# A change to a kernel

A Trainium2 kernel in raw Bass. Each change is traced through the code before it is run; then its result is given, and at the end why.

## The inputs

From the reference program:

~~~python
D_MODEL = 1024
BATCH = 1
SEQ = 1024
DEPTH = 1
MIX_WIDTH = D_MODEL
SB_HEADS = 8
SB_HEAD_DIM = 64
SB_WIDTH = SB_HEADS * SB_HEAD_DIM
SB_SCALE = SB_HEAD_DIM ** -0.5
MLA_HEADS = 4
QK_NOPE = 128
QK_ROPE = 64
V_DIM = 128
Q_LORA = 256
KV_LORA = 128
MLA_WIDTH = MLA_HEADS * V_DIM
MLA_SCALE = (QK_NOPE + QK_ROPE) ** -0.5
ROPE_BASE = 10000.0
IN_COLS = 3 * SB_WIDTH + Q_LORA + KV_LORA + QK_ROPE
D_FF = 4 * D_MODEL
BLOCK_Q = 128
NORM_EPS = 1e-6
_first_inputs = first_inputs
_narrow_inputs = first_inputs
MEM_LEN = 256
BRANCH_WIDTH = 512
N_BRANCHES = 5
GDN_HEADS = 4
GDN_HEAD_DIM = 128
GDN_CONV = 4
GDN_CHUNK = 64
CONF_WIDTH = 31
SWA_Q_HEADS = 8
SWA_KV_HEADS = 2
SWA_HEAD_DIM = 64
WINDOW = 128
REL_BUCKETS = 32
REL_MAX_DIST = 128
LRU_BLOCKS = 8
LRU_BLOCK_W = BRANCH_WIDTH // LRU_BLOCKS
LRU_CONV = 4
LRU_C = 8.0
XATTN_HEADS = 4
XATTN_HEAD_DIM = BRANCH_WIDTH // XATTN_HEADS
IN_COLS_2 = sum(SPLIT_SIZES)
_first_inputs_2 = second_inputs
def setup_inputs(seed=0):
    out = dict(first_inputs(seed))
    for name, value in second_inputs(seed + 1).items():
        if name != "x":
            out[name + "_2"] = value
    return out
def setup_inputs(seed=0):
    import zlib
    import numpy as np
    out = dict(_drawn_inputs(seed))
    spreads = {}
    factors = {'g_pre_2': 3.256,
     'g_post_2': 6.338,
     'b_in_2': 7.649,
     'a_log_2': 3.627,
     'a_dt_bias_2': 2.75,
     'a_norm_g_2': 26.596,
     'b_dw_b_2': 2.77,
     'b_ln_g_2': 29.917,
     'b_ln_b_2': 32.864,
     'c_sinks_2': 200.0,
     'rel_bias_2': 200.0,
     'd_conv_b_2': 62.376,
     'd_w_a_2': 64.0,
     'd_b_a_2': 64.0,
     'd_w_x_2': 64.0,
     'd_b_x_2': 42.896,
     'd_lambda_2': 56.408,
     'g_mem_2': 4.809,
     'd_conv_w_2': 8.0}
    for name, (base, spread) in spreads.items():
        noise = np.random.default_rng([zlib.crc32(name.encode()), seed]).standard_normal(out[name].shape)
        drawn = base * np.exp(spread * noise) if base else spread * noise
        out[name] = __import__('jax').numpy.asarray(drawn.astype(out[name].dtype))
    for name, factor in factors.items():
        out[name] = (out[name] * factor).astype(out[name].dtype)
    return out
~~~

## The kernel

This version passes the check below. Parts that the changes do not touch are left out, as marked.

~~~python
from collections import namedtuple
from contextlib import ExitStack, contextmanager
from math import pi
import numpy as np
import concourse.bass as bass
from concourse import mybir
F32 = mybir.dt.float32
I32 = mybir.dt.int32
F32R = mybir.dt.float32r
ALU = mybir.AluOpType
ACT = mybir.ActivationFunctionType
AX = mybir.AxisListType
P = 128
S = 1024
NB = S // P
D = 1024
DC = D // P
# ... lines 18 to 93 left out
class Mem:
    def __init__(self, nc):
# ... lines 96 to 100 left out
        self.res = self.at("res", A_RES, F32, DC, S)
# ... lines 102 to 125 left out
    def take_split(self, name, *shape):
        n = int(np.prod(shape))
        self.top += -self.top % 8
        parts = [self.at(f"{name}_{part}", self.top + j * n, F32R, *shape) for j, part in enumerate(("hi", "lo"))]
# ... lines 130 to 157 left out
def load_phase(nc, m, d):
# ... lines 159 to 164 left out
    with phase(nc, "params_in", "x_in", "pos_in", "reduced", "sines", "signed", "tables_out") as (
            block, params_in, x_in, pos_in, reduced, sines, signed, tables_out):
        @block.sync
        def _(sp):
# ... lines 169 to 171 left out
            sp.dma_start(m.res, d["x"].rearrange("(k p) t -> p k t", p=P)).then_inc(x_in, 16)
# ... lines 173 to 175 left out
            sp.wait_ge(x_in, 16)
# ... lines 177 to 301 left out
def gemm_phase(nc, m, w, src, kc, tiles, finish, bias=None, func=None, out=None, dst=None, tile0=0, reload=None):
# ... lines 303 to 308 left out
    with phase(nc, "weights_a", "weights_b", "w_hi", "w_lo", "product_done", "evacuated", "squared", "x_hi", "x_lo",
               "stored_a", "stored_b", "reloaded") as (
            block, weights_a, weights_b, w_hi, w_lo, product_done, evacuated, squared, x_hi, x_lo, stored_a, stored_b,
            reloaded):
        landed = (weights_a, weights_b)
# ... lines 314 to 326 left out
        def _(sp):
            def load(i, s):
                if not start(i):
                    sp.wait_ge(w_lo, 2 * i + s - 1)
                sp.dma_start(raw[:, s].rearrange("p k f -> p (k f)"), w[2 * i + s]).then_inc(landed[s], 16)
# ... lines 332 to 358 left out
        def _(act):
            def high(i, s):
                act.wait_ge(landed[s], 16 * i + 16)
# ... lines 362 to 396 left out
def rows_phase(nc, m, src, kc, w, width, tiles, out=None, dst=None):
# ... lines 398 to 400 left out
    res = dst if out is None else m.take(tiles, width)
    with phase(nc, "weights_in", "w_hi", "w_lo", "rows_done", "rows_kept", "rows_out") as (
            block, weights_in, w_hi, w_lo, rows_done, rows_kept, rows_out):
        @block.sync
        def _(sp):
            sp.dma_start(wt, w).then_inc(weights_in, 16)
            if out is not None:
                sp.wait_ge(rows_kept, tiles)
                sp.dma_start(out.rearrange("i p f -> p i f"), res).then_inc(rows_out, 16)
# ... lines 410 to 434 left out
        def _(act):
# ... lines 436 to 439 left out
            for i in range(tiles):
                act.wait_ge(rows_done, i + 1)
                act.activation(res[:, i], m.ps[:, i % 4, 0:width], ACT.Copy).then_inc(rows_kept, 1)
SB_LIM = 30.0
def woven(*lanes):
    due = [[next(lane), n, lane] for n, lane in enumerate(lanes)]
    while due:
        turn = min(due, key=lambda entry: (entry[0], entry[1]))
        at = next(turn[2], None)
        if at is None:
            due.remove(turn)
        else:
            turn[0] = at
# ... lines 453 to 475 left out
def attention_phase(nc, m, d):
# ... lines 477 to 502 left out
    N = 32
# ... lines 504 to 509 left out
    with phase(nc, "staged_a", "staged_b", "q_scaled", "z_done", "low_done", "exp_done", "ln_done", "sp_ready",
# ... lines 511 to 522 left out
        def _(sp):
# ... lines 524 to 544 left out
            woven(stick(), latent())
        @block.tensor
        def _(pe):
# ... lines 548 to 673 left out
            woven(stick(), latent())
        @block.scalar
        def _(act):
# ... lines 677 to 755 left out
            woven(stick(), latent())
# ... lines 757 to 775 left out
        def _(dve):
            def stick():
                for u in range(U + 2):
# ... lines 779 to 787 left out
                    if u >= 2 and plan.ends(u - 2):
# ... lines 789 to 791 left out
                        dve.tensor_copy(m.res[:, i, g * HALF:(g + 1) * HALF], o_ps).then_inc(o_kept, 1)
# ... lines 793 to 799 left out
            def latent():
# ... lines 801 to 837 left out
                for t in range(T + 1):
# ... lines 839 to 845 left out
                    if t >= 1:
# ... lines 847 to 849 left out
                        dve.tensor_copy(m.res[:, 4 + w // NB, w % NB * P:(w % NB + 1) * P], l_ps[:, 0:P]).then_inc(l_kept, 1)
# ... lines 851 to 857 left out
            woven(stick(), latent())
# ... lines 859 to 927 left out
    def index(self, kind, tile, half=1):
# ... lines 929 to 952 left out
def mixer_phase(nc, m, d):
# ... lines 954 to 968 left out
    res, ga, gb, acc, u = m.take(3, S), m.take(S), m.take(S), m.take(S), m.take(S + wide_pad)
    ab, ab_raw, ab_w = m.take(NB, 8), m.take(DC, 8), m.take_split("ab", DC, 8)
    sx, se, sw, sw2, sacc, sea = (m.take(NB * 4 + 4) for _ in range(6))
    merged = m.res
# ... lines 973 to 1023 left out
    with phase(nc, "weights_a", "weights_b", "w_hi", "w_lo", "unit_done", "kept_act", "kept_dve", "zeroed", "short_chain",
# ... lines 1025 to 1042 left out
            block, weights_a, weights_b, w_hi, w_lo, unit_done, kept_act, kept_dve, zeroed, short_chain,
# ... lines 1044 to 1061 left out
        landed, stored = (weights_a, weights_b), (stored_a, stored_b, stored_c)
# ... lines 1063 to 1070 left out
        def _(sp):
            def weights():
                for n, (kind, j) in enumerate(st.slots):
                    yield pace(max(st.done_at[n - 2], 0)) if n >= 2 else -10.0 + n
                    if n >= 2:
                        sp.wait_ge(w_lo, n - 1)
                    to = raw[:, n % 2]
                    if kind == "in2":
                        sp.dma_start(to, d["w_in2"][j]).then_inc(landed[n % 2], 16)
                    elif kind == "gate":
                        sp.dma_start(to, d["w_gate"][j]).then_inc(landed[n % 2], 16)
                    elif kind == "br":
                        sp.dma_start(to, d["w_br"][j // DC, j % DC // 2]).then_inc(landed[n % 2], 16)
                    else:
                        sp.dma_start(to, d["w_out"][j]).then_inc(landed[n % 2], 16)
# ... lines 1086 to 1135 left out
            def windows():
                for w in range(U):
# ... lines 1138 to 1159 left out
                    cut = slice(n * P, (n + 1) * P) if n == 0 else slice((n - 1) * P, (n + 1) * P)
                    for half in range(2):
                        sp.dma_start(wk[64 * half:64 * half + 64, n % 2, :, 0:width],
                                     d["in2"][T_CK].rearrange("(a p) t -> p a t", a=2)[:, :, cut]).then_inc(wk_in[n % 2], 16)
                    sp.dma_start(wv[:, n % 2, 0:width], d["in2"][T_CV, :, cut]).then_inc(wk_in[n % 2], 16)
# ... lines 1165 to 1212 left out
            def residual():
                yield pace(st.n_merge + 4)
                sp.wait_ge(merged_lo, DC)
                sp.dma_start(m.res, d["res"].rearrange("k p t -> p k t")).then_inc(reloaded, 16)
                sp.wait_ge(reloaded, 16)
            woven(residual(), weights(), long_stores(), memory(), delta_in(), delta_out(), band(), windows(), windows_out(), lru(),
                  conformer(), branches())
        @block.tensor
        def _(pe):
            def gemm():
                for n, unit in enumerate(st.units):
                    s = None if unit.slot is None else unit.slot % 2
                    out = gp[st.bank(n)] if unit.kind != "ab" else gp[st.bank(n)][0:8]
                    for k in range(unit.kc):
# ... lines 1227 to 1244 left out
                        else:
                            cut = slice((unit.at + k) * P, (unit.at + k + 1) * P)
                            hi, lo = ws.hi[:, s, cut], ws.lo[:, s, cut]
# ... lines 1248 to 1406 left out
            def windows():
                for w in range(U + 1):
# ... lines 1409 to 1423 left out
                    if w < U:
# ... lines 1425 to 1437 left out
                        else:
                            pe.wait_ge(wq_in, 16 * (n + 1))
                            pe.wait_ge(wk_in[n % 2], 48 * (n // 2 + 1))
                            for t in range(2):
                                for half in range(2):
                                    part = slice(64 * half, 64 * half + 64)
                                    mm = pe.matmul(pb[half][:, t * MEM:t * MEM + width], wq[part, 0, 2 * g + t],
                                                   wk[part, n % 2, g, 0:width], start=True, stop=True)
# ... lines 1446 to 1496 left out
            woven(prepare(), inverse(), scan(), windows(), lru(), memory(), decay_rates(), conformer(), gemm())
        @block.scalar
        def _(act):
            run = Tables(act)
            def gemm():
                def high(n):
                    act.wait_ge(landed[n % 2], 16 * (n // 2) + 16)
# ... lines 1504 to 1512 left out
                for n, unit in enumerate(st.units):
# ... lines 1514 to 1520 left out
                    elif unit.kind == "in2":
# ... lines 1522 to 1536 left out
                        else:
# ... lines 1538 to 1540 left out
                            run(halves(res[:, q % 3])[h], ps, ACT.Identity, bias=shift).then_inc(kept_act, 1)
                            if h == 1:
                                act.wait_ge(kept_act, st.kept_by_act(n + 1))
                                act.dma_start(d["in2"][j], res[:, q % 3]).then_inc(stored[q % 3], 16)
# ... lines 1545 to 1562 left out
            def convolved():
                for q in range(N_CONV):
# ... lines 1565 to 1567 left out
                    if j < T_DX:
                        run(res[:, q % 3], res[:, q % 3], ACT.Silu).then_inc(silu_done, 1)
                        act.wait_ge(silu_done, j + 1)
                    act.dma_start(d["in2"][j], res[:, q % 3]).then_inc(stored[q % 3], 16)
# ... lines 1572 to 1759 left out
            woven(prepare(), inverse(), scan(), windows(), lru(), memory(), decay_rates(), rates(), conformer(), convolved(),
# ... lines 1761 to 1769 left out
        def _(dve):
            def short_convs():
# ... lines 1772 to 1775 left out
                for q in range(N_CONV):
# ... lines 1777 to 1781 left out
                    for k in range(CONVK):
                        yield pace(st.index("in2", j) + 1) + 1.0 + 1.8 * k
                        xs, to = x[:, q % 2], res[:, q % 3]
# ... lines 1785 to 1985 left out
            def windows():
                for w in range(U + 2):
# ... lines 1988 to 1998 left out
                    if 1 <= w <= U:
# ... lines 2000 to 2012 left out
                        part = sc[:, r, :, 0:width]
                        dve.tensor_tensor(part, part, ri[:, r].unsqueeze(2).to_broadcast([P, 4, width]), ALU.mult).then_inc(p_scaled, 1)
# ... lines 2015 to 2063 left out
                        dve.wait_ge(y_hi, q + 1)
                        dve.tensor_tensor(y.lo[:, k], raw_y[:, q % 4], y.hi[:, k].bitcast(F32), ALU.subtract).then_inc(y_lo, 1)
            def products():
                for n, unit in enumerate(st.units):
                    if unit.kind != "br":
                        continue
                    yield pace(n + 1) + 0.2
                    b, t, h = unit.tile // DC, unit.tile % DC, unit.half
                    gate, to = halves(sg[:, t % 2])[h], halves(merged[:, t])[h]
                    gated = st.index("gate", unit.tile, h)
                    if n == st.n_in2 + 4:
                        for r in range(3):
                            dve.wait_ge(stored[r], 16 * ((len(held) + 2 - r) // 3))
                    dve.wait_ge(*kept(gated))
                    dve.wait_ge(unit_done, n + 1)
                    if b == BRANCHES[0]:
                        dve.tensor_tensor(to, gate, gp[st.bank(n)], ALU.mult).then_inc(kept_dve, 1)
                    else:
                        dve.tensor_tensor(gate, gate, gp[st.bank(n)], ALU.mult).then_inc(kept_dve, 1)
                        dve.wait_ge(*kept(n))
                        dve.tensor_tensor(to, to, gate, ALU.add).then_inc(added, 1)
            def merged_split():
                for k in range(DC):
                    yield merged_due(k) + 1.2
                    dve.wait_ge(merged_hi, k + 1)
                    dve.tensor_tensor(m.split.lo[:, k], merged[:, k], m.split.hi[:, k].bitcast(F32), ALU.subtract).then_inc(merged_lo, 1)
            woven(prepare(), inverse(), scan(), windows(), band(), lru(), memory(), decay_rates(), conformer(), short_convs(),
                  branches(), products(), merged_split(), long_convs())
A_Y = A_WORK + 6 * S
A_T = A_Y + 2 * DC * S
FeedUnit = namedtuple("FeedUnit", "kind tile half slot")
class Feed:
    def __init__(self):
        self.slots, self.units = [], []
        self.passes("o", 0)
        for part in range(FF_PARTS):
            base = part * DC
            if part == 0:
                self.slots += [("up", 0), ("up", 1)]
                s = len(self.slots) - 2
                self.units += [FeedUnit("up", t, h, s + t) for h in range(2) for t in range(2)]
            for j in range(2 if part == 0 else 0, DC):
                self.both("up", base + j)
            if part < FF_PARTS - 1:
                for j in range(DC):
                    self.both("down", base + j)
            else:
                self.passes("down", base)
        self.done_at = {u.slot: n + 1 for n, u in enumerate(self.units)}
    def passes(self, kind, base):
        for h in range(2):
            for j in range(DC):
                self.slots.append((kind, base + j))
                self.units.append(FeedUnit(kind, base + j, h, len(self.slots) - 1))
    def both(self, kind, tile):
        self.slots.append((kind, tile))
        self.units += [FeedUnit(kind, tile, h, len(self.slots) - 1) for h in range(2)]
    def index(self, kind, tile, half):
        return next(n for n, u in enumerate(self.units) if (u.kind, u.tile, u.half) == (kind, tile, half))
    def ups(self, n):
        return sum(u.kind == "up" for u in self.units[:n])
    def adds(self, n):
        return n - self.ups(n)
def feed_phase(nc, m, d, ao):
    st = Feed()
    N, RING, TICK = len(st.units), 6, 5.5
    m.clear(top=A_WORK)
    raw, ws = m.take(2, S), m.take_split("w", 2, S)
    hidden = Split(m.at("hidden_hi", A_Y, F32R, DC, S), m.at("hidden_lo", A_Y + DC * S, F32R, DC, S))
    square = m.at("hidden_plain", A_Y + DC * S, F32, DC, S)
    xn = m.split
    plain = m.at("normed_plain", A_SPLIT + DC * S, F32, DC, S)
    m.clear(top=A_T)
    tmp, sq, total = m.take(2, HALF), m.take(2, HALF), m.take(2, HALF)
    gains = m.take(DC)
    res = m.res
    free = m.at("free", A_SPLIT, F32, DC, S)
    sum_a = [total[:, 0], halves(free[:, 6])[1]]
    sum_b = [total[:, 1], halves(free[:, 7])[1]]
    root, both_roots = total[:, 0], total[:, 1]
# ... lines 2144 to 2149 stand in the diff
        return st.adds(st.index(kind, tile, half) + 1)
    def hidden_by(tile, half):
        return st.ups(st.index("up", tile, half) + 1)
    def sum_of(n):
        h, j = n // DC, n % DC
        return h * (DC - 1) + max(j, 1)
    with phase(nc, "weights_a", "weights_b", "w_hi", "w_lo", "unit_done", "relu_done", "squared", "h_hi", "h_lo", "added",
               "x_first", "x_second", "mlp_squared", "mlp_added", "mlp_summed", "mlp_logged", "mlp_rooted", "mlp_scaled",
               "mlp_hi", "lo_even", "lo_odd", "gains_ready", "fin_squared", "pre_squared", "fin_added", "pre_added",
               "sums_done", "fin_logged", "fin_inverse", "fin_rooted", "pre_sum", "pre_logged", "pre_rooted", "roots_ready",
               "u_scaled", "u_hi", "u_even", "u_odd", "res_ready", "spilled") as (
            block, weights_a, weights_b, w_hi, w_lo, unit_done, relu_done, squared, h_hi, h_lo, added,
            x_first, x_second, mlp_squared, mlp_added, mlp_summed, mlp_logged, mlp_rooted, mlp_scaled,
            mlp_hi, lo_even, lo_odd, gains_ready, fin_squared, pre_squared, fin_added, pre_added,
            sums_done, fin_logged, fin_inverse, fin_rooted, pre_sum, pre_logged, pre_rooted, roots_ready,
            u_scaled, u_hi, u_even, u_odd, res_ready, spilled):
        landed, x_in = (weights_a, weights_b), (x_first, x_second)
        def slot_due(n):
            return TICK * st.done_at[n - 2] if n >= 2 else -4.0 + n
        @block.sync
        def _(sp):
            def weights():
                for n, (kind, j) in enumerate(st.slots):
                    yield slot_due(n) - 6.0
                    if n >= 2:
                        sp.wait_ge(w_lo, n - 1)
                    if kind == "o":
                        source = d["w_o"][j]
                    elif kind == "up":
                        source = d["w_mlp"][j // DC * 2 * DC + j % DC]
                    else:
                        source = d["w_mlp"][j // DC * 2 * DC + DC + j % DC]
# ... lines 2182 to 2197 stand in the diff
                sp.wait_ge(spilled, 128)
            woven(weights(), residual(), spill())
        @block.tensor
        def _(pe):
            def units():
                for n, (kind, j, h, slot) in enumerate(st.units):
                    source = {"o": ao, "up": xn, "down": hidden}[kind]
                    bank = m.ps[:, n % RING]
                    for kk in range(DC):
                        yield TICK * (n + kk / DC)
                        if kk == 0:
                            pe.wait_ge(w_lo, slot + 1)
                            if n >= RING:
                                if st.units[n - RING].kind == "up":
                                    pe.wait_ge(relu_done, st.ups(n - RING + 1))
                                else:
                                    pe.wait_ge(added, st.adds(n - RING + 1))
                        if kind == "up" and j == 0:
                            if kk % 2:
                                pe.wait_ge(lo_odd, 4 * h + kk // 2 + 1)
                            else:
                                pe.wait_ge(lo_even, 4 * h + kk // 2 + 1)
                        if kind == "down" and j % DC == 0:
                            pe.wait_ge(h_lo, hidden_by(j + kk, h))
                        cut = slice(kk * P, (kk + 1) * P)
                        hi, lo = ws.hi[:, slot % 2, cut], ws.lo[:, slot % 2, cut]
                        xh, xl = halves(source.hi[:, kk])[h], halves(source.lo[:, kk])[h]
                        pe.matmul(bank, hi, xh, start=kk == 0, stop=False)
                        pe.matmul(bank, hi, xl, start=False, stop=False)
                        mm = pe.matmul(bank, lo, xh, start=False, stop=kk == DC - 1)
# ... lines 2228 to 2241 stand in the diff
                        pe.wait_ge(fin_logged, 1)
# ... lines 2243 to 2248 stand in the diff
        @block.scalar
        def _(act):
            act.preload_act_table_set(LN_EXP)
            def weights():
                for n in range(len(st.slots)):
                    yield slot_due(n) + 0.1
                    act.wait_ge(landed[n % 2], 16 * (n // 2) + 16)
                    if n >= 2:
                        act.wait_ge(unit_done, st.done_at[n - 2])
                    act.activation(ws.hi[:, n % 2], raw[:, n % 2], ACT.Copy).then_inc(w_hi, 1)
            def hidden_units():
                for n, (kind, j, h, _) in enumerate(st.units):
                    if kind != "up":
                        continue
                    u = st.ups(n)
                    yield TICK * (n + 1) + 0.0
                    act.wait_ge(unit_done, n + 1)
                    if u >= 2:
                        act.wait_ge(squared, u - 1)
                    act.activation(tmp[:, u % 2], m.ps[:, n % RING], ACT.Relu).then_inc(relu_done, 1)
# ... lines 2269 to 2275 stand in the diff
                        n = h * DC + j
                        act.wait_ge(added, added_by("o", j, h))
# ... lines 2278 to 2284 stand in the diff
                    act.activation(total[:, h], total[:, h], ACT.Exp, scale=-0.5).then_inc(mlp_rooted, 1)
                    for j in range(DC):
# ... lines 2287 to 2293 stand in the diff
                        n = h * DC + j
                        act.wait_ge(added, added_by("down", last_down + j, h))
                        if n >= 2:
                            act.wait_ge(fin_added, sum_of(n - 2))
                        act.activation(sq[:, j % 2], halves(res[:, j])[h], ACT.Square).then_inc(fin_squared, 1)
# ... lines 2299 to 2305 stand in the diff
                        act.wait_ge(u_scaled, DC)
                    act.activation(root, a_ps, ACT.Ln, bias=m.c(C_EPS, 1), scale=1.0 / D).then_inc(fin_logged, 1)
                    act.wait_ge(fin_logged, h + 1)
                    if h == 0:
                        act.wait_ge(sums_done, 2)
# ... lines 2311 to 2326 stand in the diff
                for n in range(len(st.slots)):
                    yield slot_due(n) + 1.3
                    pool.wait_ge(w_hi, n + 1)
                    pool.tensor_tensor(ws.lo[:, n % 2], raw[:, n % 2], ws.hi[:, n % 2].bitcast(F32), ALU.subtract).then_inc(w_lo, 1)
            def low():
                for h in range(2):
                    for j in range(1, DC, 2):
                        yield o_end[h] + 6.7 + 1.1 * j
                        pool.wait_ge(mlp_hi, h * DC + j + 1)
                        pool.tensor_tensor(halves(xn.lo[:, j])[h], halves(plain[:, j])[h], halves(xn.hi[:, j])[h].bitcast(F32),
# ... lines 2337 to 2343 stand in the diff
            woven(low(), weights())
        @block.vector
        def _(dve):
            dve.tensor_tensor(gains, m.p("final_g", 0, 8), m.p("pre_g", 0, 8), ALU.mult).then_inc(gains_ready, 1)
            def adds():
                for n, (kind, j, h, _) in enumerate(st.units):
                    if kind == "up":
# ... lines 2351 to 2358 stand in the diff
                for n, (kind, j, h, _) in enumerate(st.units):
                    if kind != "up":
                        continue
                    u = st.ups(n)
                    part = halves(square[:, j % DC])[h]
                    yield TICK * (n + 1) + 0.9
                    dve.wait_ge(relu_done, u + 1)
                    dve.tensor_tensor(part, tmp[:, u % 2], tmp[:, u % 2], ALU.mult).then_inc(squared, 1)
                    yield TICK * (n + 1) + 2.4
# ... lines 2368 to 2374 stand in the diff
                        dve.wait_ge(mlp_squared, h * DC + j + 1)
# ... lines 2376 to 2381 stand in the diff
                            dve.wait_ge(mlp_rooted, h + 1)
                        dve.scalar_tensor_tensor(halves(plain[:, j])[h], halves(res[:, j])[h], m.p("mlp_g", j), total[:, h],
                                                 ALU.mult, ALU.mult).then_inc(mlp_scaled, 1)
                        if j % 2:
# ... lines 2386 to 2392 stand in the diff
                        n = h * DC + j
                        if n == 1:
                            dve.wait_ge(mlp_scaled, 2 * DC)
                        dve.wait_ge(fin_squared, n + 1)
                        if j >= 2:
                            dve.wait_ge(fin_added, h * (DC - 1) + j - 1)
                        dve.tensor_tensor(sum_a[h], sq[:, 0] if j == 1 else sum_a[h], sq[:, j % 2], ALU.add).then_inc(fin_added, 1)
                        dve.wait_ge(pre_squared, n + 1)
# ... lines 2401 to 2419 stand in the diff
                            dve.wait_ge(u_hi, h * DC + j)
# ... lines 2421 to 2431 stand in the diff
    norm_phase(nc, m, m.act, m.act, m.p("post_g", 0, 8), DC, (m.take(2, S), m.take(S)), residual=m.res, out=d["out"])
SCRATCH = {
    "rope": (2, P, S), "in1": (13, P, S), "v_sb": (NB, P, BW), "k_rope": (ROPE, S), "q_rope": (2 * P, S),
    "mla_q": (MLA_H, P, S), "mla_k": (MLA_H, P, S), "mla_v": (NB, P, BW),
"in2": (N_IN2, P, S), "band": (8, P, 384), "res": (DC, P, S), "mem_k": (BT, P, MEM), "mem_v": (MEM // P, P, BW), "y": (NBR * BT, P, S),
}
def first_block(nc, m, d):
    load_phase(nc, m, d)
    m.clear(top=A_WORK)
    norm_phase(nc, m, m.res, m.split, m.p("attn_g", 0, 8), DC, (m.take(2, S), m.take(S)))
    m.clear(top=A_WORK)
    gemm_phase(nc, m, d["w_in1"], m.split, DC, 13, "store", out=d["in1"])
    m.clear(top=A_WORK)
    rows_phase(nc, m, m.split, DC, d["w_v1"], BW, NB, d["v_sb"])
    attention_phase(nc, m, d)
    m.clear(top=A_WORK, end=A_Y)
    scratch = (m.take(2, S), m.take(S))
    ao = Split(m.at("attended_hi", A_Y, F32R, DC, S), m.at("attended_lo", A_Y + DC * S, F32R, DC, S))
    norm_phase(nc, m, m.res[:, 0:4], ao[:, 0:4], m.p("sb_g", 0, 4), 4, scratch)
    norm_phase(nc, m, m.res[:, 4:8], ao[:, 4:8], m.p("mla_g", 0, 4), 4, scratch)
    feed_phase(nc, m, d, ao)
def program(nc, d):
    for name, shape in SCRATCH.items():
        d[name] = nc.dram_tensor("scratch_" + name, shape, F32).ap()
    m = Mem(nc)
    first_block(nc, m, d)
    second_block(nc, m, d)
def layout(inp):
    g = {k: np.asarray(v) for k, v in inp.items()}
    def tiles(w):
        k, n = w.shape
        return np.ascontiguousarray(w.reshape(k // P, P, n // P, P).transpose(2, 1, 0, 3).reshape(n // P, P, k))
    def rows(w):
        k, n = w.shape
        return np.ascontiguousarray(w.reshape(k // P, P, n).transpose(1, 0, 2))
    def cols(v):
        return v.reshape(-1, P).T
    def swap(w):
        k, n = w.shape
        return w.reshape(k, n // ROPE, 2, ROPE // 2)[:, :, ::-1].reshape(k, n)
    w_in, w_qb, w_kvb = g["w_in"][0], g["w_q_b"][0], g["w_kv_b"][0]
    kr = w_in[:, 1920:1984]
    qb = w_qb.reshape(Q_LORA, MLA_H, NOPE + ROPE)
    qr = qb[:, :, NOPE:].reshape(Q_LORA, MLA_H * ROPE)
    kvb = w_kvb.reshape(KV_LORA, MLA_H, 2 * P)
    out = {
        "x": np.ascontiguousarray(g["x"][0].T),
        "positions": g["positions"],
        "w_in1": tiles(np.concatenate([w_in[:, 0:1024], w_in[:, 1536:1920], kr, kr, swap(kr), swap(kr)], 1)),
        "w_v1": rows(w_in[:, 1024:1536]),
        "w_qn": tiles(qb[:, :, :NOPE].reshape(Q_LORA, -1)),
        "w_qr": tiles(np.concatenate([qr, swap(qr)], 1)),
        "w_kn": tiles(kvb[:, :, :P].reshape(KV_LORA, -1)),
        "w_vm": rows(np.ascontiguousarray(kvb[:, :, P:]).reshape(KV_LORA, -1)),
        "w_o": tiles(g["w_o"][0]),
        "w_mlp": np.concatenate([tiles(part) for up_down in zip(np.split(g["w_up"][0], FF_PARTS, axis=1),
                                                                np.split(g["w_down"][0], FF_PARTS, axis=0))
                                 for part in up_down]),
    }
    w2, b2 = g["w_in_2"][0], g["b_in_2"][0]
    off = np.cumsum([0, 1536, 512, 4, 4, 1024, 512, 512, 256, 512, 512, 512, 512, 512, 5120])
    (qkv, az, be, al, glu, bz, cq, ckv, cz, dx, dz, eq, ez, gate) = [(off[n], off[n + 1]) for n in range(14)]
    def pick(a):
        halves_of = [a[..., lo:lo + BW].reshape(a.shape[:-1] + (BT, P)) for lo in (glu[0], glu[0] + BW)]
        pairs = np.stack(halves_of, -2).reshape(a.shape[:-1] + (2 * BW,))
        part = [a[..., qkv[0]:qkv[1]], a[..., dx[0]:dx[1]], pairs]
        part += [a[..., lo:hi] for lo, hi in (cq, ckv, eq, az, bz, cz, dz, ez)]
        return np.concatenate(part, -1)
    wbr = g["w_br_2"][0]
    def diagonal(w):
        t = np.zeros((BT, P, P), w.dtype)
        for n in range(BT):
            t[n, :64, :64] = w[2 * n]
            t[n, 64:, 64:] = w[2 * n + 1]
        return np.ascontiguousarray(t.transpose(1, 0, 2))
    def taps(w):
        k, c = w.shape
        return w.T.reshape(c // P, P, k).transpose(1, 0, 2).reshape(P, -1)
    def spread(v):
        return np.broadcast_to(v.reshape(1, -1), (P, v.size))
# ... lines 2512 to 2553 left out
~~~

## The check

Each version is built for the chip and then run in the instruction-level simulator with its race detector on. The run must end, and the outputs must be finite and agree with the reference within bounds. A version can fail by a data race, a semaphore race, a deadlock, NaN or inf, wrong values, a read of memory that it has not written, or a refusal by the build. The simulator fills memory that was never written with NaN and refuses most reads of bytes that still belong to an earlier tile.

## Change 1, to the kernel above

~~~diff
--- before.py
+++ after.py
@@ -2144,6 +2144,7 @@
     n_ps, a_ps, b_ps = m.ps[:, 6], m.ps[:, 6], m.ps[:, 7]
     first_up = st.index("up", 0, 0)
     last_down = (FF_PARTS - 1) * DC
+    calm = (2.2, 1.1)
     o_end = [TICK * (DC * (h + 1)) for h in range(2)]
     d_end = [TICK * (st.index("down", last_down + DC - 1, h) + 1) for h in range(2)]
     def added_by(kind, tile, half):
@@ -2182,16 +2183,15 @@
                     sp.dma_start(raw[:, n % 2], source).then_inc(landed[n % 2], 16)
             def residual():
                 for h in range(2):
-                    yield -2.0 + 30.0 * h
                     cut = slice(h * HALF, (h + 1) * HALF)
-                    for part in range(2):
-                        sp.dma_start(res[:, 4 * part:4 * part + 4, cut],
-                                     d["x"][4 * part * P:4 * (part + 1) * P, cut].rearrange("(k p) t -> p k t", p=P)).then_inc(x_in[h], 16)
+                    for j in range(DC):
+                        yield TICK * (h * DC + j) - 7.5
+                        sp.dma_start(res[:, j, cut], d["x"][j * P:(j + 1) * P, cut]).then_inc(x_in[h], 16)
             def spill():
                 for h in range(2):
                     cut = slice(h * HALF, (h + 1) * HALF)
                     for part in range(4):
-                        yield d_end[h] + 24.0 + 1.4 * part
+                        yield d_end[h] + 14.0 + calm[h] * (DC + 1.2 * part)
                         sp.wait_ge(res_ready, DC * h + 2 * part + 2)
                         sp.dma_start(d["res"][2 * part:2 * part + 2, :, cut].rearrange("k p t -> p k t"),
                                      res[:, 2 * part:2 * part + 2, cut]).then_inc(spilled, 16)
@@ -2228,14 +2228,14 @@
                     mm.then_inc(unit_done, 1)
             def mlp_norm():
                 for h in range(2):
-                    yield o_end[h] + (6.0 if h == 0 else 3.0)
+                    yield o_end[h] + 3.0
                     pe.wait_ge(mlp_added, (DC - 1) * (h + 1))
                     if h:
                         pe.wait_ge(mlp_logged, 1)
                     pe.matmul(n_ps, m.c(C_ONE), total[:, h], start=True, stop=True).then_inc(mlp_summed, 1)
             def last_norms():
                 for h in range(2):
-                    yield d_end[h] + 5.0
+                    yield d_end[h] + 4.0
                     if h == 0:
                         pe.wait_ge(mlp_logged, 2)
                     else:
@@ -2243,6 +2243,7 @@
                         pe.wait_ge(pre_sum, 1)
                     pe.wait_ge(fin_added, (DC - 1) * (h + 1))
                     pe.matmul(a_ps, m.c(C_ONE), sum_a[h], start=True, stop=True).then_inc(sums_done, 1)
+                    yield d_end[h] + 4.6
                     pe.wait_ge(pre_added, (DC - 1) * (h + 1))
                     pe.matmul(b_ps, m.c(C_ONE), sum_b[h], start=True, stop=True).then_inc(sums_done, 1)
             woven(units(), mlp_norm(), last_norms())
@@ -2269,7 +2270,7 @@
                     yield TICK * (n + 1) + 1.6
                     act.wait_ge(squared, u + 1)
                     act.activation(halves(hidden.hi[:, j % DC])[h], halves(square[:, j % DC])[h], ACT.Copy).then_inc(h_hi, 1)
-            def mlp_norm():
+            def mlp_sums():
                 for h in range(2):
                     for j in range(DC):
                         yield o_end[h] - TICK * (DC - 1 - j) + 1.0
@@ -2278,7 +2279,9 @@
                         if n >= 2:
                             act.wait_ge(mlp_added, sum_of(n - 2))
                         act.activation(sq[:, j % 2], halves(res[:, j])[h], ACT.Square).then_inc(mlp_squared, 1)
-                    yield o_end[h] + (6.4 if h == 0 else 3.4)
+            def mlp_roots():
+                for h in range(2):
+                    yield o_end[h] + 3.4
                     act.wait_ge(mlp_summed, h + 1)
                     act.activation(total[:, h], n_ps, ACT.Ln, bias=m.c(C_EPS, 1), scale=1.0 / D).then_inc(mlp_logged, 1)
                     act.wait_ge(mlp_logged, h + 1)
@@ -2287,7 +2290,7 @@
                         yield o_end[h] + 6.0 + 1.1 * j
                         act.wait_ge(mlp_scaled, h * DC + j + 1)
                         act.activation(halves(xn.hi[:, j])[h], halves(plain[:, j])[h], ACT.Copy).then_inc(mlp_hi, 1)
-            def last_norms():
+            def last_sums():
                 for h in range(2):
                     for j in range(DC):
                         yield d_end[h] - TICK * (DC - 1 - j) + 1.0
@@ -2299,7 +2302,9 @@
                         if n >= 2:
                             act.wait_ge(pre_added, sum_of(n - 2))
                         act.activation(tmp[:, j % 2], halves(res[:, j])[h], ACT.Square, scale=m.p("final_g", j)).then_inc(pre_squared, 1)
-                    yield d_end[h] + 6.0
+            def last_roots():
+                for h in range(2):
+                    yield d_end[h] + 4.8
                     act.wait_ge(sums_done, 2 * h + 1)
                     if h:
                         act.wait_ge(res_ready, DC)
@@ -2311,16 +2316,16 @@
                     act.activation(both_roots, root, ACT.Exp, scale=-1.0).then_inc(fin_inverse, 1)
                     act.wait_ge(fin_inverse, h + 1)
                     act.activation(root, root, ACT.Exp, scale=-0.5).then_inc(fin_rooted, 1)
-                    yield d_end[h] + 9.0
+                    yield d_end[h] + 7.8
                     act.wait_ge(pre_sum, h + 1)
                     act.activation(both_roots, both_roots, ACT.Ln, bias=m.c(C_EPS, 1), scale=1.0 / D).then_inc(pre_logged, 1)
                     act.wait_ge(pre_logged, h + 1)
                     act.activation(both_roots, both_roots, ACT.Exp, scale=-0.5).then_inc(pre_rooted, 1)
                     for j in range(DC):
-                        yield d_end[h] + 12.0 + 1.1 * j
+                        yield d_end[h] + 10.8 + calm[h] * j
                         act.wait_ge(u_scaled, h * DC + j + 1)
                         act.activation(halves(xn.hi[:, j])[h], halves(plain[:, j])[h], ACT.Copy).then_inc(u_hi, 1)
-            woven(hidden_units(), weights(), mlp_norm(), last_norms())
+            woven(hidden_units(), weights(), mlp_sums(), mlp_roots(), last_sums(), last_roots())
         @block.gpsimd
         def _(pool):
             def weights():
@@ -2337,7 +2342,7 @@
                                            ALU.subtract).then_inc(lo_odd, 1)
                 for h in range(2):
                     for j in range(1, DC, 2):
-                        yield d_end[h] + 12.7 + 1.1 * j
+                        yield d_end[h] + 11.5 + calm[h] * j
                         pool.wait_ge(u_hi, h * DC + j + 1)
                         pool.tensor_tensor(halves(xn.lo[:, j])[h], halves(plain[:, j])[h], halves(xn.hi[:, j])[h].bitcast(F32),
                                            ALU.subtract).then_inc(u_odd, 1)
@@ -2351,8 +2356,8 @@
                         continue
                     yield TICK * (n + 1) + 0.1
                     dve.wait_ge(unit_done, n + 1)
-                    if n in (0, DC):
-                        dve.wait_ge(x_in[h], 32)
+                    if kind == "o":
+                        dve.wait_ge(x_in[h], 16 * (j + 1))
                     part = halves(res[:, j % DC])[h]
                     dve.tensor_tensor(part, m.ps[:, n % RING], part, ALU.add).then_inc(added, 1)
             def hidden_units():
@@ -2368,7 +2373,7 @@
                     dve.wait_ge(h_hi, u + 1)
                     dve.tensor_tensor(halves(hidden.lo[:, j % DC])[h], part, halves(hidden.hi[:, j % DC])[h].bitcast(F32),
                                       ALU.subtract).then_inc(h_lo, 1)
-            def mlp_norm():
+            def mlp_sums():
                 for h in range(2):
                     for j in range(1, DC):
                         yield o_end[h] - TICK * (DC - 1 - j) + 1.8
@@ -2376,6 +2381,8 @@
                         if j >= 2:
                             dve.wait_ge(mlp_added, h * (DC - 1) + j - 1)
                         dve.tensor_tensor(total[:, h], sq[:, 0] if j == 1 else total[:, h], sq[:, j % 2], ALU.add).then_inc(mlp_added, 1)
+            def mlp_scales():
+                for h in range(2):
                     for j in range(DC):
                         yield o_end[h] + 5.4 + 1.1 * j
                         if j == 0:
@@ -2386,7 +2393,7 @@
                             dve.wait_ge(mlp_hi, h * DC + j)
                             dve.tensor_tensor(halves(xn.lo[:, j - 1])[h], halves(plain[:, j - 1])[h],
                                               halves(xn.hi[:, j - 1])[h].bitcast(F32), ALU.subtract).then_inc(lo_even, 1)
-            def last_norms():
+            def last_sums():
                 for h in range(2):
                     for j in range(1, DC):
                         yield d_end[h] - TICK * (DC - 1 - j) + 1.8
@@ -2401,19 +2408,21 @@
                         if j >= 2:
                             dve.wait_ge(pre_added, h * (DC - 1) + j - 1)
                         dve.tensor_tensor(sum_b[h], tmp[:, 0] if j == 1 else sum_b[h], tmp[:, j % 2], ALU.add).then_inc(pre_added, 1)
-                    yield d_end[h] + 7.5
+            def last_roots():
+                for h in range(2):
+                    yield d_end[h] + 7.0
                     dve.wait_ge(fin_inverse, h + 1)
                     dve.wait_ge(sums_done, 2 * h + 2)
                     dve.tensor_tensor(both_roots, b_ps, both_roots, ALU.mult).then_inc(pre_sum, 1)
                     dve.wait_ge(fin_rooted, h + 1)
                     dve.wait_ge(pre_rooted, h + 1)
-                    yield d_end[h] + 10.4
+                    yield d_end[h] + 9.4
                     dve.tensor_tensor(both_roots, both_roots, root, ALU.mult).then_inc(roots_ready, 1)
                     dve.wait_ge(roots_ready, h + 1)
                     if h == 0:
                         dve.wait_ge(gains_ready, 1)
                     for j in range(DC):
-                        yield d_end[h] + 11.4 + 1.1 * j
+                        yield d_end[h] + 10.2 + calm[h] * j
                         dve.scalar_tensor_tensor(halves(plain[:, j])[h], halves(res[:, j])[h], gains[:, j:j + 1], both_roots,
                                                  ALU.mult, ALU.mult).then_inc(u_scaled, 1)
                         if j % 2:
@@ -2421,11 +2430,11 @@
                             dve.tensor_tensor(halves(xn.lo[:, j - 1])[h], halves(plain[:, j - 1])[h],
                                               halves(xn.hi[:, j - 1])[h].bitcast(F32), ALU.subtract).then_inc(u_even, 1)
                     for j in range(DC):
-                        yield d_end[h] + 21.0 + 0.7 * j
+                        yield d_end[h] + 10.2 + calm[h] * (DC + 0.6 * j)
                         part = halves(res[:, j])[h]
                         dve.wait_ge(u_scaled, h * DC + j + 1)
                         dve.scalar_tensor_tensor(part, part, m.p("final_g", j), root, ALU.mult, ALU.mult).then_inc(res_ready, 1)
-            woven(adds(), hidden_units(), mlp_norm(), last_norms())
+            woven(adds(), hidden_units(), mlp_sums(), mlp_scales(), last_sums(), last_roots())
 def second_block(nc, m, d):
     mixer_phase(nc, m, d)
     m.clear(top=A_WORK, end=A_ACT)
~~~

### Trace

1. Hunks, in the diff's order.
   - `calm = (2.2, 1.1)`: a new constant used only in yields.
   - SP `residual`: two DMAs of four tiles per half become eight DMAs of one tile per half. All eight increment `x_in[h]` by 16, with a yield before each.
   - SP `spill`: yield times only.
   - PE `mlp_norm` and `last_norms`: yield times, plus a new yield between the `a_ps` matmul (bank 6) and the `b_ps` matmul (bank 7).
   - ACT: `mlp_norm` splits into `mlp_sums` and `mlp_roots`, and `last_norms` into `last_sums` and `last_roots`; times move.
   - Pool `low`: times.
   - DVE `adds`: `if n in (0, DC): wait x_in[h] >= 32` becomes a wait of `16 * (j + 1)` for each "o" unit.
   - DVE: the same generator splits, with times moved.

2. Shapes of the new residual DMAs. `res[:, j, cut]` is [128, 512] and `d["x"][j * P:(j + 1) * P, cut]` is [128, 512]. Both are F32 with partitions on dim 0. The eight tiles j = 0..7 by two halves cover all of `res`, as the old 4-tile pieces did. The operands are legal and no byte is left unwritten.

3. Order on SP around these DMAs. `slot_due(n) - 6.0` gives weight 0 at -10 and weight 1 at -9. Later weights are at 5.5·done_at[n-2] - 6, so weight 2 is at -0.5 and weight 3 at 5.0. Residual trips for h = 0 are at -7.5, -2.0, 3.5, 9.0, up to 31.0 for j = 7; h = 1 runs from 36.5 to 75.0. The SP program is therefore w0, w1, x0, x1, `wait w_lo >= 1`, w2, x2, `wait w_lo >= 2`, w3, x3, and so on. No instruction stands between x0 and x1, and SP never waits on `x_in` at all.

4. What does `dve.wait_ge(x_in[h], 16 * (j + 1))` guarantee? For n = 0 (h = 0, j = 0) it needs `x_in[0] >= 16`. Increments come from x0 (16 pieces, one per SDMA engine) and from x1 (16 more), and possibly x2, on the same semaphore. The Trainium skill, page "DMA: Bandwidth & Descriptors", says that DMAs issued on one queue do not complete in issue order. It also says that two DMAs in flight on one semaphore can fill each other's count, so the threshold passes before the earlier one has fully landed.
   A mix such as 10 from x0 and 6 from x1 gives 16. Then `dve.tensor_tensor(part, m.ps[:, n % RING], part, ALU.add)` reads and rewrites `res[:, 0]` first half while x0 is still writing part of it.

5. Could something order x1 after x0's arrival, so that the count of 16 belongs to x0 alone? Before x1, SP has executed only w0, w1 and x0, none followed by a wait that covers x0. For x2 the intervening wait is `w_lo >= 1`. That comes from Pool's first split, which depends on `w_hi` and `landed[0]`, hence on weight 0 and not on x0. For x3 it is `w_lo >= 2`, which depends on weight 1.
   A middle trip: x7 follows weight 7, which waits `w_lo >= 6`, meaning slots 0..5 are split. Slot 5's `w_hi` waits `unit_done >= done_at[3]` = 4. Units 0..3 are below `RING` = 6, so PE waits for no `added` there. Nothing in that chain reaches `x_in`, so neighbouring DMAs of half 0 can be outstanding together. The suspicion stands.

6. Does the second half differ? x(1, j) is issued at slot index 8 + j, and `x_in[1]` is a separate semaphore. Its first two DMAs have weight 9 with `w_lo >= 8` between them. Slot 7's split waits unit 5, and DVE's first `x_in[1]` wait stands before unit 8's add, so there is no path from x(1,0). In the last pair, weight 15 waits slots to 13, that is unit 11 done, which waits `added >= 7`: only half 0. The partial waits in half 1 are open too. The wait for j = 7 asks for 128, all the increments, and is sound. The old version waited 32 of 32, the complete count, before any add of that half.

7. Do other waits read a shared DMA semaphore in part? `landed[n % 2]` alternates, and a reissue follows `w_lo`, which follows the earlier landing. `spilled` is awaited at 128 = 8·16, complete. These close.

8. Does splitting ACT and DVE into separate lanes break buffers? In the MLP norm, half 1's first Square at o_end[1] - 37.5 = 50.5 comes after the h = 0 Ln at 47.4. `sq` slots are guarded by `mlp_added >= sum_of(n - 2)`: at n = 8 this is 6, the sum that last read `sq[:, 0]`; at n = 9 it is 7. `total[:, 1]` is written by half 1's sums while half 0's scale reads `total[:, 0]`. No overlap.

9. In the last norms, `sum_a[1]` and `sum_b[1]` lie in `free` tiles 6 and 7, second half, which alias `xn.hi`. Half 0's `u_hi` writes only first halves of those tiles. `root` and `both_roots` are reused at h = 1 behind `res_ready >= DC` and `u_scaled >= DC`. Banks 6 and 7 are reused on PE behind `fin_logged` and `pre_sum`. These hold.

10. Could the new order deadlock? PE's `mlp_norm` at 47.0 falls inside unit 8 and waits `mlp_added >= 7`. That needs unit 7's add (DVE 44.1), its Square (45.0) and the sum (45.8), none of which needs unit 8. PE's `last_norms` at d_end[0] + 4 likewise needs only half-0 units. In `spill` h = 0, part 0 is at d_end[0] + 31.6, and `res_ready` 2 is issued by DVE near +29.1. Weights that DVE's earlier adds need are queued ahead of it. No cycle is seen.

11. Weighing. The reshaped lanes look sound. The fault is `16 * (j + 1)` on `x_in[h]`: seven waits per half can each be met by increments of different in-flight DMAs. The first is met at unit 0 on every schedule, because x0 and x1 are issued back to back with no order between their completions. The possible overlap in `res` is its consequence, so a data race ranks second. A semaphore race is forecast.

Verdict before the run: it fails with a semaphore race (chance of passing: 5 in 100).

### Result

The version failed with a semaphore race.

~~~text
SemaphoreRace: DVE (I-9317) waits for semaphore $110 x_first_4255 >= 16, which can be met by SP (I-4261) (incremented it to 16) and also by SP (I-4268) (incremented it to 64): on hardware the wait may pass after either.
~~~

## Why change 1 failed

Another version passed the same check. Against the failing version:

~~~diff
--- before.py
+++ after.py
@@ -2155,16 +2155,16 @@
         h, j = n // DC, n % DC
         return h * (DC - 1) + max(j, 1)
     with phase(nc, "weights_a", "weights_b", "w_hi", "w_lo", "unit_done", "relu_done", "squared", "h_hi", "h_lo", "added",
-               "x_first", "x_second", "mlp_squared", "mlp_added", "mlp_summed", "mlp_logged", "mlp_rooted", "mlp_scaled",
+               "x_a", "x_b", "x_c", "x_d", "mlp_squared", "mlp_added", "mlp_summed", "mlp_logged", "mlp_rooted", "mlp_scaled",
                "mlp_hi", "lo_even", "lo_odd", "gains_ready", "fin_squared", "pre_squared", "fin_added", "pre_added",
                "sums_done", "fin_logged", "fin_inverse", "fin_rooted", "pre_sum", "pre_logged", "pre_rooted", "roots_ready",
                "u_scaled", "u_hi", "u_even", "u_odd", "res_ready", "spilled") as (
             block, weights_a, weights_b, w_hi, w_lo, unit_done, relu_done, squared, h_hi, h_lo, added,
-            x_first, x_second, mlp_squared, mlp_added, mlp_summed, mlp_logged, mlp_rooted, mlp_scaled,
+            x_a, x_b, x_c, x_d, mlp_squared, mlp_added, mlp_summed, mlp_logged, mlp_rooted, mlp_scaled,
             mlp_hi, lo_even, lo_odd, gains_ready, fin_squared, pre_squared, fin_added, pre_added,
             sums_done, fin_logged, fin_inverse, fin_rooted, pre_sum, pre_logged, pre_rooted, roots_ready,
             u_scaled, u_hi, u_even, u_odd, res_ready, spilled):
-        landed, x_in = (weights_a, weights_b), (x_first, x_second)
+        landed, x_in = (weights_a, weights_b), (x_a, x_b, x_c, x_d)
         def slot_due(n):
             return TICK * st.done_at[n - 2] if n >= 2 else -4.0 + n
         @block.sync
@@ -2186,7 +2186,10 @@
                     cut = slice(h * HALF, (h + 1) * HALF)
                     for j in range(DC):
                         yield TICK * (h * DC + j) - 7.5
-                        sp.dma_start(res[:, j, cut], d["x"][j * P:(j + 1) * P, cut]).then_inc(x_in[h], 16)
+                        n = h * DC + j
+                        if n >= 4:
+                            sp.wait_ge(x_in[n % 4], 16 * (n // 4))
+                        sp.dma_start(res[:, j, cut], d["x"][j * P:(j + 1) * P, cut]).then_inc(x_in[n % 4], 16)
             def spill():
                 for h in range(2):
                     cut = slice(h * HALF, (h + 1) * HALF)
@@ -2357,7 +2360,7 @@
                     yield TICK * (n + 1) + 0.1
                     dve.wait_ge(unit_done, n + 1)
                     if kind == "o":
-                        dve.wait_ge(x_in[h], 16 * (j + 1))
+                        dve.wait_ge(x_in[n % 4], 16 * (n // 4 + 1))
                     part = halves(res[:, j % DC])[h]
                     dve.tensor_tensor(part, m.ps[:, n % RING], part, ALU.add).then_inc(added, 1)
             def hidden_units():
~~~

The rule comes from the code, the message and the DMA skill page: a partial count reached by several DMAs in flight does not say which of them landed. SP issues `sp.dma_start(res[:, j, cut], ...).then_inc(x_in[h], 16)` eight times per half on one semaphore and never waits on it. DVE waits `16 * (j + 1)` before each "o" add. The message names a DMA reaching 16 and one reaching 64, the fourth increment; these are likely j = 0 and j = 3 of the first half. Between them SP waits only for `w_lo` 1 and 2, which weights 0 and 1 produce, so both can be in flight when DVE waits for 16.

The DMA page says completion is not in issue order and that two DMAs sharing a semaphore can fill each other's count. A chip would be harmed: the add can read and rewrite `res[:, 0]` before its tile has fully landed. No chip run is shown.

The repair cures it. Four semaphores, `x_in[n % 4]`, with SP waiting `16 * (n // 4)` before reuse, leave one DMA in flight on each, and DVE waits `16 * (n // 4 + 1)`, that DMA's full count. The original passing kernel was protected because its wait of 32 was the total of its two DMAs per half.

The trace in hindsight. The forecast was right, and step 4 decided it, with step 3 giving the issue order.

Step 5 is false in "Nothing in that chain reaches `x_in`". ACT runs in order: its Square for j = 2, at 17.5, waits `added >= 3` and precedes slot 5's conversion at 22.1. The chain therefore passes DVE's first three `x_in` waits. Those counts can be filled in parts by several DMAs, so the step's conclusion that neighbouring DMAs can be outstanding together is not refuted, but it does not follow from the reason given. The pairs of neighbours stay unordered.

Step 6 is false in "unit 11 done, which waits `added >= 7`: only half 0". `st.adds(6)` is 6, and slot 13's conversion at 66.1 follows half 1's Square for j = 2 at 61.5, which waits `added >= 11`.

Step 9's aliasing of `free` and `xn.hi` rests on left-out lines of `Mem`. The possible overlap in `res` goes with the repair.

To carry over. When one load is split into several DMAs that are consumed piece by piece, check that every increment a partial wait does not count is ordered after that wait or after the increments it counts; keeping at most one DMA in flight per semaphore is one way. In-order issue on one queue does not make an intermediate count belong to the first DMA.
